# A change to a kernel

A Trainium2 kernel in raw Bass. Each change is traced through the code before it is run; then its result is given, and at the end why.

## The inputs

From the reference program:

~~~python
D_MODEL = 1024
BATCH = 1
SEQ = 512
DEPTH = 2
CHUNK = 64
N_MIXERS = 2
POOL_WINDOWS = (2, 4, 8, 16)
N_POOL_GROUPS = len(POOL_WINDOWS)
POOL_GROUP_DIM = D_MODEL // N_POOL_GROUPS
CONV_WIDTH = 3
D_FF = ((8 * D_MODEL // 3 + 255) // 256) * 256
N_SUB = 3
N_MOD = 3
RMS_EPS = 1e-6
N_POOL_LAYERS = (DEPTH + 1) // 2
N_CONV_LAYERS = DEPTH // 2
DEPTH_2 = 1
GRID_W = 64
CTX_LEN = 256
HEAD_DIM = 128
N_Q_HEADS = 8
N_KV_HEADS = 2
Q_PER_KV = N_Q_HEADS // N_KV_HEADS
Q_BLOCK = 128
ROPE_THETA = 10000.0
GLA_HEADS = 4
GLA_DK = D_MODEL // (2 * GLA_HEADS)
GLA_DV = D_MODEL // GLA_HEADS
GLA_GATE_RANK = 16
GLA_GATE_NORM = 16.0
GLA_CHUNK = 64
D_FF_2 = 4 * D_MODEL
EPS = 1e-6
IN_SIZES = (
    N_KV_HEADS * HEAD_DIM,
    N_KV_HEADS * HEAD_DIM,
    GLA_HEADS * GLA_DK,
    GLA_HEADS * GLA_DV,
    GLA_GATE_RANK,
    GLA_GATE_RANK,
    N_Q_HEADS * HEAD_DIM,
    GLA_HEADS * GLA_DK,
    GLA_HEADS * GLA_DV,
    D_MODEL,
    D_MODEL,
)
N_CTX_GROUPS = 6
def setup_inputs(seed=0):
    out = dict(first_inputs(seed))
    for name, value in second_inputs(seed + 1).items():
        if name != "x":
            out[name + "_2"] = value
    return out
def setup_inputs(seed=0):
    import zlib
    import numpy as np
    out = dict(_drawn_inputs(seed))
    spreads = {}
    factors = {'ctx_2': 3.956,
     'c_ctx_2': 3.236,
     'norm1_2': 8.0,
     'q_norm_2': 8.0,
     'k_norm_2': 8.0,
     'w_gk_fwd_2': 5.098,
     'b_gk_fwd_2': 22.434,
     'w_gk_bwd_2': 4.707,
     'b_gk_bwd_2': 21.472,
     'gla_norm_2': 23.188,
     'norm2_2': 16.267}
    for name, (base, spread) in spreads.items():
        noise = np.random.default_rng([zlib.crc32(name.encode()), seed]).standard_normal(out[name].shape)
        drawn = base * np.exp(spread * noise) if base else spread * noise
        out[name] = jnp.asarray(drawn.astype(out[name].dtype))
    for name, factor in factors.items():
        out[name] = (out[name] * factor).astype(out[name].dtype)
    return out
~~~

## The kernel

This version passes the check below. Parts that the changes do not touch are left out, as marked.

~~~python
from contextlib import ExitStack
import numpy as np
import concourse.bass as bass
from concourse import mybir
P = 128
D = 1024
KD = D // P
T = 512
TC = 256
TA = T + TC
F = 2816
FH = F // P // 2
EPS = 1e-6
POOL_WINDOWS = (2, 4, 8, 16)
CONV_WIDTH = 3
HD = 128
# ... lines 17 to 20 left out
DV = 256
RANK = 16
# ... lines 23 to 36 left out
VEC_COLS = {}
# ... lines 38 to 44 left out
N_GROUPS = 8
N_MODS = 24 * N_GROUPS
IN_UNITS = FH
# ... lines 48 to 50 left out
U_POOL = FFN_UNITS
# ... lines 52 to 56 left out
U_D = U_Q + NQ // 2
U_WO = U_D + 16
# ... lines 59 to 69 left out
def host_tables():
    ident = np.eye(P, dtype=np.float32)
    half = HD // 2
# ... lines 73 to 99 left out
class At:
    def __init__(self, base, i=None, stride=0):
        self.base, self.i, self.stride = base, i, stride
# ... lines 103 to 111 left out
    def half(self):
        return At(self.base // 2, self.i, self.stride // 2)
    @property
    def slot(self):
        return self.base % 2
def wait(eng, sem, at):
    assert at.base > 0 or at.i is None
    if at.base > 0:
        eng.wait_ge(sem, at.v)
def at(n):
    return At(n)
# ... lines 123 to 136 left out
def build(nc, ins, out):
    ctx_ = ExitStack()
    with ctx_:
        def sb(name, shape, dt=F32):
            return ctx_.enter_context(nc.sbuf_tensor(name, shape, dt))
        def psum(name, shape):
            return ctx_.enter_context(nc.psum_tensor(name, shape, F32))
        def sem(name):
            return ctx_.enter_context(nc.semaphore(name))
        W_RAW = [sb(f"w_raw{s}", [P, FULL]) for s in range(2)]
        W_BASE = nc.sbuf_base
        W_HI = [sb(f"w_hi{s}", [P, FULL], F32R) for s in range(2)]
        W_LO = [sb(f"w_lo{s}", [P, FULL], F32R) for s in range(2)]
        X = sb("x_res", [P, KD, T])
        H_HI = sb("h_hi", [P, KD, TA], F32R)
        H_LO = sb("h_lo", [P, KD, TA], F32R)
        IDENT = sb("ident", [P, P])
        ONES_D = sb("ones_d", [P, 2])
        ONES = sb("ones", [P, P])
        ONES_HD = sb("ones_hd", [P, 1])
        EPS_C = sb("eps_c", [P, 1])
        VECS = sb("vecs", [P, NVEC])
        MOD_SUMS = sb("mod_sums", [P, N_MODS + 16])
# ... lines 160 to 166 stand in the diff
        PAD = (W_BASE - nc.sbuf_base) % 512
        if PAD:
            sb("pad", [P, PAD // 4])
        FLEX = sb("flex", [P, FLEX_KB * 256])
        FLEX0 = nc.sbuf_base - FLEX_KB * 1024
        def view(name, kb, shape, dt=F32):
            return nc.alloc_sbuf_tensor_at(name, shape, dt, offset=FLEX0 + int(kb * 1024))
# ... lines 174 to 179 left out
        SA = [view(f"silu_a{s}", 68 + 2 * s, [P, T]) for s in range(2)]
        GT = [view(f"g_t{s}", 72 + 2 * s, [P, T]) for s in range(2)]
        NT = GT + SA
        ZT = [view(f"pool_z{n}", 16 + 4 * n, [P, 4, 2 * P]) for n in range(2)]
        POOL = view("pool_tab", 76, [P, len(POOL_WINDOWS), 2 * P + 16])
        U_T = [view(f"conv_u{s}", 32 + 3 * s, [P, T + 2]) for s in range(2)]
        C_T = [view(f"conv_c{s}", 38 + 2 * s, [P, T]) for s in range(2)]
# ... lines 187 to 193 stand in the diff
        W_GK = view("w_gk", 21.5, [P, 2, P])
        LRT = view("low_rank", 23, [P, TA])
        KQ = view("gla_kq", 26, [P, 2, TA])
        KT, QT = KQ[:, 0, :], KQ[:, 1, 0:T]
        V = view("gla_v", 32, [P, TA // P, DV])
        BB = view("gla_b", 38, [P, 2 * TA + 4])
        B = [BB[:, d * TA:(d + 1) * TA] for d in range(2)]
        T1 = view("gla_t1", 44.25, [P, TA])
        T2 = view("gla_t2", 47.25, [P, TA])
        SG = [view(f"gla_sg{n}", 44.25 + 2 * n, [P, T]) for n in range(2)]
# ... lines 204 to 237 left out
        STAT = sb("stat", [P, 64])
        PS = psum("ps", [P, 8 * T])
        BANK = [PS[:, b * T:(b + 1) * T] for b in range(8)]
# ... lines 241 to 245 left out
        evac_done = sem("evac_done")
# ... lines 247 to 252 left out
        ada_used = [sem(f"ada_used{h}") for h in range(2)]
        mod_read = sem("mod_read")
        mod_done = sem("mod_done")
# ... lines 256 to 263 left out
        sq_made = sem("sq_made")
        sq_summed = sem("sq_summed")
        ms_made = sem("ms_made")
        rt_made = sem("rt_made")
        rs_made = sem("rs_made")
        diag_made = sem("diag_made")
# ... lines 270 to 275 stand in the diff
        pool_out = sem("pool_out")
        pool_added = sem("pool_added")
# ... lines 278 to 281 left out
        cv_3 = sem("cv_3")
        cz_made = sem("cz_made")
# ... lines 284 to 290 stand in the diff
         k_rb, k_x, k_rot, k_cos, k_sin, k_made, vs_made, q_sq, q_rot, q_rt, q_rs, q_sc, q_cos,
         q_sin, q_made, k_hi_made, k_ready, q_sum, q_hi_made, sc_made, mx_made, nb_made, p_exp,
         p_rr, p_norm, p_t, pt_made, pv_made, at_made, a_hi_made, a_ready, sig_made, y_a, y_g,
# ... lines 294 to 300 stand in the diff
            k_diag k_rb k_x k_rot k_cos k_sin k_made vs_made q_sq q_rot q_rt q_rs q_sc q_cos
            q_sin q_made k_hi_made k_ready q_sum q_hi_made sc_made mx_made nb_made p_exp
# ... lines 303 to 306 left out
        def vec(name, n=0):
            return VECS[:, VEC_COLS[name][0] + n:VEC_COLS[name][0] + n + 1]
        def vecs(name, a, b):
            return VECS[:, VEC_COLS[name][0] + a:VEC_COLS[name][0] + b]
        SUMS = KD - 2
        FFN_GROUPS = [(1, 2), (3, 4), (5, 6), (7, 8)]
# ... lines 313 to 319 stand in the diff
            for n in range(4):
                sp.dma_start(X[:, 2 * n:2 * n + 2, :], ins["x"][:, 2 * n:2 * n + 2, :]).then_inc(in_landed[n], 16)
            def unit(u, kt, width, *src):
                wait(sp, lo_done, u - 1)
                dst = W_RAW[u.slot][:, 0:kt * width * len(src)]
                if len(src) == 2:
                    dst = dst.rearrange("p (k g m) -> p k g m", k=kt, g=2)
                    for g in range(2):
                        sp.dma_start(dst[:, :, g, :], src[g]).then_inc(landed[u.slot], 16)
                else:
                    dst = dst.rearrange("p (k m) -> p k m", k=kt)
                    for rows in (slice(0, kt // 2), slice(kt // 2, kt)):
                        sp.dma_start(dst[:, rows, :], src[0][:, rows, :]).then_inc(landed[u.slot], 16)
# ... lines 333 to 360 left out
            each(sp, 4, 0, 0, lambda j: unit(
                j + (U_CONV + 8), KD, 2 * P, w_cin[:, :, 0, bass.ds(j.times(2 * P).v, 2 * P)]))
            each(sp, 4, 0, 2, lambda j: unit(
                j + (U_CONV + 12), KD, 2 * P, w_cout[:, :, bass.ds(j.times(2 * P).v, 2 * P)]))
            ffn(3)
# ... lines 366 to 372 stand in the diff
                for s in range(2):
                    hd, u = At(s - 2, i, 2), At(U_G + 3 * s - 6, i, 6)
# ... lines 375 to 377 left out
                    if s == 0:
                        sp.wait_ge(wgk_zero, 1)
                    head_cols = bass.ds(hd.times(DK).v, DK)
                    sp.wait_ge(pe_done, u.v)
                    sp.dma_start(W_GK[0:RANK, 0, :], ins["w_gk_fwd_2"][0][:, head_cols]).then_inc(wgk_landed, 16)
                    sp.dma_start(W_GK[RANK:2 * RANK, 1, :], ins["w_gk_bwd_2"][0][:, head_cols]).then_inc(wgk_landed, 16)
# ... lines 384 to 415 left out
        def _(pool):
# ... lines 417 to 420 left out
            nc.gpsimd.memset(EPS_C[:], EPS).then_inc(const_ready, 1)
            pool.wait_ge(first_used, 16)
            for n in range(2):
                pool.dma_start(COND[n + 1][:], ins["conds"][n + 1:n + 2, :].broadcast_to([P, D])).then_inc(cond_2_landed, 16)
            pool.dma_start(POOL[:], ins["t_pool"]).then_inc(pool_landed, 16)
            def ada(g, k):
                wait(pool, ada_used[0], k + 8 * (g - 1))
                pool.dma_start(ADA[0][:], ins["ada_t"][:, bass.ds((k + (24 * g - 8)).v, 1), :]).then_inc(ada_landed[0], 16)
                if g < N_GROUPS:
# ... lines 430 to 435 stand in the diff
            pool.wait_ge(evac_done, U_LR)
            nc.gpsimd.memset(W_GK[0:2 * RANK], 0.0).then_inc(wgk_zero, 1)
        @block.scalar
        def _(act):
            def split_hi(u):
                act.wait_ge(landed[u.slot], (u.half().times(32) + 32).v)
                wait(act, pe_done, u - 1)
                n = unit_size(u.base)
                nc.scalar.copy(W_HI[u.slot][:, 0:n], W_RAW[u.slot][:, 0:n]).then_inc(hi_done, 1)
            def squares(r, ready, tiles=range(KD)):
                for k in tiles:
# ... lines 447 to 455 stand in the diff
            def h_hi(r, g, ahead=None):
                for k in range(KD):
                    act.wait_ge(xr_made, KD * r + k + 1)
                    nc.scalar.activation(H_HI[:, k, 0:T], NT[k % 4][:], ACT.Identity,
                                         bias=MODS[:, 24 * g + k:24 * g + k + 1]).then_inc(h_hi_made, 1)
                    if ahead is not None and k == 3:
                        split_hi(at(ahead))
            def after_ffn(f):
                return lambda k: act.wait_ge(evac_done, U_FFN[f] + FFN_UNITS - OUT_UNITS + k + 1)
            def ffn(f):
                for half in range(2):
                    base = U_FFN[f] + half * (IN_UNITS + OUT_UNITS)
                    def in_unit(j):
                        u = j + base
                        if half or j.i is not None or j.base:
                            split_hi(u + 1)
                        act.wait_ge(pe_done, (u + 1).v)
                        wait(act, evac_done, u - 1)
                        nc.scalar.activation(SA[u.slot][:], BANK[2 * u.slot][:], ACT.Silu).then_inc(silu_made, 1)
                        if f == half == 0 and j.i is None and j.base == 1:
# ... lines 476 to 487 stand in the diff
            act.dma_start(VECS[:], ins["vecs"]).then_inc(vec_landed, 16)
# ... lines 489 to 491 left out
            squares(0, lambda k: act.wait_ge(in_landed[k // 2], 16))
            split_hi(at(0))
# ... lines 494 to 526 left out
            def cv_unit(j):
# ... lines 528 to 531 left out
                wait(act, evac_done, u - 1)
                nc.scalar.copy(C_T[u.slot][:], BANK[2 * u.slot][:]).then_inc(cv_c, 1)
            each(act, 8, 2, 0, cv_unit)
            each(act, 4, 0, 0, lambda j: split_hi(j + (U_CONV + 9)))
            each(act, 4, 0, 2, lambda j: split_hi(j + (U_CONV + 13)))
            squares(5, lambda k: act.wait_ge(evac_done, U_CONV + 12 + k // 2 + 1))
# ... lines 538 to 556 stand in the diff
                    e = EL[n % 2]
                    act.wait_ge(lv_d, (hd.times(len(LEVELS)) + (n + 1)).v)
                    nc.scalar.activation(e[:, 0, :], e[:, 0, :], ACT.Exp, scale=-1.0 / 16)
                    nc.scalar.activation(e[:, 1, :], e[:, 1, :], ACT.Exp, scale=1.0 / 16).then_inc(lv_e, 1)
            with act.Fori(0, GH_ // 2) as i:
                for s in range(2):
                    hd, u = At(s, i, 2), At(U_G + 3 * s, i, 6)
                    split_hi(u + 1)
                    for d in range(2):
                        zd = hd.times(2) + (d + 1)
                        bias = VECS[:, bass.ds((hd + VEC_COLS[("b_gk_fwd_2", "b_gk_bwd_2")[d]][0]).v, 1)]
                        act.wait_ge(z_made, zd.v)
# ... lines 569 to 603 left out
            with act.Fori(0, NKV) as kv:
                for ui in range(2):
# ... lines 606 to 617 left out
                    for m in range(2):
                        a = At(2 * ui + m, kv, 4)
                        def exp_p(c):
                            act.wait_ge(nb_made, (a.times(4) + (c + 1)).v)
                            nc.scalar.activation(PP[c % 2][:], WIDE[4 + 2 * (c % 2)], ACT.Exp, bias=STAT[:, 34 + c % 2:35 + c % 2],
                                                 scale=STAT[:, 16 + 4 * m + c:17 + 4 * m + c],
# ... lines 624 to 634 left out
            for k in range(KD):
                nc.scalar.copy(A_HI[:, k, :], AT_T[:, k, :]).then_inc(a_hi_made, 1)
            for k in range(KD):
                nc.scalar.copy(L_HI[:, k, :], O_T[:, k, :]).then_inc(a_hi_made, 1)
# ... lines 639 to 645 left out
                split_hi(u + 2)
            act.wait_ge(evac_done, U_WO)
# ... lines 648 to 656 stand in the diff
                    split_hi(u + 1)
                    act.wait_ge(pe_done, (u + 1).v)
                    act.wait_ge(evac_done, u.v)
                    for m in range(2):
                        nc.scalar.activation(SA[m][:], BANK[2 * u.slot + m][:], ACT.Relu).then_inc(relu_made, 1)
# ... lines 662 to 668 left out
        def _(dve):
# ... lines 670 to 692 left out
            def modulation(g):
# ... lines 694 to 700 left out
                add = nc.vector.tensor_tensor(MODS[:, a:b], MOD_SUMS[:, a:b], VECS[:, a:b], ALU.add)
                if g == 6:
                    add = nc.vector.tensor_tensor(MODS[:, N_MODS:N_MODS + 16], MOD_SUMS[:, N_MODS:N_MODS + 16],
# ... lines 704 to 714 left out
                if g < N_GROUPS:
                    gain = vecs("norm_g", 8 * g, 8 * g + 8) if g < 6 else vecs(("norm1_2", "norm2_2")[g - 6], 0, 8)
                    last = nc.vector.scalar_tensor_tensor(GAIN[:, 8 * g:8 * g + 8], MODS[:, 24 * g + 8:24 * g + 16], 1.0,
                                                          gain, ALU.add, ALU.mult)
                    if g == 6:
                        last = nc.vector.scalar_tensor_tensor(GAIN[:, 64:72], MODS[:, N_MODS + 8:N_MODS + 16], 1.0, gain, ALU.add, ALU.mult)
                last.then_inc(mod_done, 1)
            def square_sums(r, tiles=range(KD)):
                sq = SA if r == 7 else GT
                for k in tiles:
                    if k == 1:
                        dve.wait_ge(sq_made, KD * r + 2)
                        nc.vector.tensor_tensor(SSQ[:], sq[0][:], sq[1][:], ALU.add).then_inc(sq_summed, 1)
                    elif 2 <= k < KD - 1:
# ... lines 729 to 734 stand in the diff
                dve.wait_ge(rs_made, r + 1)
                if r == 0:
                    dve.wait_ge(tab_landed, 16)
                nc.vector.tensor_tensor(DIAG[:], IDENT[:].rearrange("p (c t) -> p c t", c=1).broadcast_to([P, 4, P]),
                                        RSTD4[:, 0:4].rearrange("p (c t) -> p c t", t=1).broadcast_to([P, 4, P]), ALU.mult).then_inc(diag_made, 1)
            def normed(r, k, dst, gain):
                if k == 0:
                    dve.wait_ge(rb_made, r + 1)
                nc.vector.scalar_tensor_tensor(dst, X[:, k, :], gain, BANK[5][:], ALU.mult, ALU.mult).then_inc(xr_made, 1)
            def norm_split(r, g, ahead=None, tiles=range(KD)):
                def lo(k):
# ... lines 746 to 754 stand in the diff
                    normed(r, k, NT[k % 4][:], GAIN[:, 8 * g + k:8 * g + k + 1])
                    if k >= 1:
                        lo(k - 1)
                    if ahead is not None and k == 5:
                        split_lo(at(ahead))
                lo(KD - 1)
# ... lines 761 to 764 left out
            def ffn(f):
                for half in range(2):
# ... lines 767 to 769 left out
                    def in_unit(j):
# ... lines 771 to 773 left out
                        if j.i is not None:
                            ada(g, j - 2)
                        dve.wait_ge(silu_made, (q + 1).v)
                        nc.vector.tensor_tensor(GT[u.slot][:], SA[u.slot][:], BANK[2 * u.slot + 1][:], ALU.mult).then_inc(evac_done, 1)
                        dve.wait_ge(evac_done, (u + 1).v)
                        tile = lambda b: b[:, bass.ds(j.v, 1), :].rearrange("p a t -> p (a t)")
# ... lines 780 to 785 stand in the diff
                        split_lo(u + 1)
                        if m.i is None and m.base == 0:
# ... lines 788 to 797 stand in the diff
                if n % 2 == 0:
                    dve.wait_ge(first_landed[n // 2], 16)
                mod_column(ADA_FIRST[n // 2][:, n % 2, :], 0, at(n)).then_inc(first_used, 1)
                if n % 2:
                    square_sums(0, (n // 2,))
            split_lo(at(0))
# ... lines 804 to 842 left out
            def b_unit(j):
# ... lines 844 to 846 left out
                for a in range(2):
# ... lines 848 to 858 left out
                    nc.vector.tensor_tensor(tile(Z_LO), GT[a][:], tile(Z_HI).bitcast(F32), ALU.subtract).then_inc(z_ready, 1)
            each(dve, 4, 0, 0, b_unit)
            def out_pair(j):
                u = j + (U_CONV + 12)
                split_lo(u + 1)
                if j.i is None and j.base == 3:
                    square_sums(5, range(6))
                dve.wait_ge(pe_done, (u + 1).v)
                for a in range(2):
                    last = add_branch(j.times(2) + a, BANK[2 * u.slot + a], 4)
                last.then_inc(evac_done, 1)
# ... lines 870 to 909 stand in the diff
                zd = hd.times(2) + (d + 1)
                b = B[d]
                bx = b[:, 0:T].rearrange("p (c t) -> p c t", c=NC_)
                dve.wait_ge(z_out, zd.v)
                nc.vector.scalar_tensor_tensor(T2[:], T1[:], -1.0, T1[:], ALU.mult, ALU.min).then_inc(z_min, 1)
                dve.wait_ge(z_ln, zd.v)
                nc.vector.scalar_tensor_tensor(T1[:], T1[:], 0.0, T2[:], ALU.min, ALU.subtract).then_inc(g_made, 1)
                dve.wait_ge(g_made, zd.v)
                if d == 0:
                    nc.vector.tensor_tensor_scan(b[:, 0:T], KEEP[:], T1[:, 0:T], 0.0, ALU.mult, ALU.add)
                    nc.vector.tensor_tensor_scan(b[:, T:TA], KEEP[:, 0:TC], T1[:, T:TA], 0.0, ALU.min, ALU.add).then_inc(b_made, 1)
# ... lines 921 to 1053 left out
            with dve.Fori(0, NKV) as kv:
                for ui in range(2):
# ... lines 1056 to 1080 left out
                    for m in range(2):
                        a = At(2 * ui + m, kv, 4)
                        def bias(c):
# ... lines 1084 to 1110 left out
            with dve.Fori(0, KD) as i:
# ... lines 1112 to 1121 left out
                nc.vector.tensor_tensor(y, y, SGB[1][:], ALU.add).then_inc(evac_done, 1)
            for k in range(KD):
                dve.wait_ge(y_hi_made, k + 1)
                nc.vector.tensor_tensor(H_LO[:, k, 0:T], Y[:, k, :], H_HI[:, k, 0:T].bitcast(F32), ALU.subtract).then_inc(y_ready, 1)
            def out_pair(j):
# ... lines 1127 to 1139 stand in the diff
                    split_lo(u + 1)
                    for m in range(2):
# ... lines 1142 to 1144 left out
                        mul = nc.vector.tensor_tensor(GT[m][:], SA[m][:], BANK[2 * u.slot + m], ALU.mult)
# ... lines 1146 to 1166 left out
        def _(pe):
            def products(u, kt, tiles, rhs_hi, rhs_lo, ready=None, banks=None, cols=T, bank_cols=0, first=True):
# ... lines 1169 to 1174 left out
                lo = W_LO[u.slot][:, 0:n].rearrange("p (k m) -> p k m", k=kt)
                for k in range(kt):
                    if ready:
                        ready(k)
                    for m in range(tiles):
                        dst = banks[m][:, bank_cols:bank_cols + cols]
# ... lines 1181 to 1183 left out
                        last = pe.matmul(dst, lo[:, k, c], rhs_hi(k), start=False, stop=(k == kt - 1))
# ... lines 1185 to 1187 left out
            def norm(r):
                pe.wait_ge(sq_summed, SUMS * (r + 1))
# ... lines 1190 to 1196 stand in the diff
                pe.wait_ge(diag_made, r + 1)
                pe.matmul(BANK[5][:], ONES[:], DIAG[:].rearrange("p c t -> p (c t)"), start=True, stop=True).then_inc(rb_made, 1)
            def ffn(f):
                for half in range(2):
                    base = U_FFN[f] + half * (IN_UNITS + OUT_UNITS)
                    q0 = (2 * f + half) * FH
                    pe.wait_ge(lo_done, base + 1)
                    if half == 0:
                        pe.wait_ge(h_ready, H_BASE[FFN_NORM[f]] + 1)
                    def in_unit(j):
                        ready = None
# ... lines 1208 to 1213 stand in the diff
                        products(m + (base + IN_UNITS), FH, 1, h_part(G_HI), h_part(G_LO), ready).then_inc(pe_done, 1)
                    each(pe, OUT_UNITS, 2, 2, out_unit)
            pe.wait_ge(const_ready, 3)
            norm(0)
            ffn(0)
            norm(1)
            pe.wait_ge(lo_done, U_POOL + 1)
            hi = W_HI[U_POOL % 2][:].rearrange("p (g k m) -> p g k m", g=4, k=2)
            lo = W_LO[U_POOL % 2][:].rearrange("p (g k m) -> p g k m", g=4, k=2)
            def by_token(gi):
                pe.wait_ge(h_ready, H_BASE[1] + 2 * gi + 2)
                if gi >= 2:
                    pe.wait_ge(zt_made, 2 * gi - 2)
                for c in range(NC_):
                    dst = BANK[2 * (gi % 2) + c // 2][:, 2 * P * (c % 2):2 * P * (c % 2 + 1)]
# ... lines 1229 to 1234 left out
            def pooled(gi):
# ... lines 1236 to 1240 left out
                for a in range(2):
                    dst, m = BANK[4 + 3 * a], slice(a * P, (a + 1) * P)
# ... lines 1243 to 1260 left out
            def cv_unit(j):
                ready = (lambda k: pe.wait_ge(h_ready, H_BASE[4] + k + 1)) if j.base == 0 else None
                products(j + U_CONV, KD, 2, h_part(H_HI), h_part(H_LO), ready).then_inc(pe_done, 1)
            each(pe, 8, 2, 0, cv_unit)
            each(pe, 4, 0, 0, lambda j: products(j + (U_CONV + 8), KD, 2, h_part(H_HI), h_part(H_LO)).then_inc(pe_done, 1))
            def out_pair(j):
                ready = (lambda k: pe.wait_ge(z_ready, k + 1)) if j.base == 0 else None
                products(j + (U_CONV + 12), KD, 2, h_part(Z_HI), h_part(Z_LO), ready).then_inc(pe_done, 1)
# ... lines 1269 to 1285 stand in the diff
                return pe.matmul(dst, a_lo, b_hi, start=False, stop=last)
            def ctx_products(u, cols, width, dst):
                hi = W_HI[u.slot][:, 0:KD * width].rearrange("p (k m) -> p k m", k=KD)
                lo = W_LO[u.slot][:, 0:KD * width].rearrange("p (k m) -> p k m", k=KD)
                for k in range(KD):
                    last = exact(dst, hi[:, k, cols], lo[:, k, cols], H_HI[:, k, T:TA], H_LO[:, k, T:TA], k == 0, k == KD - 1)
                return last
            def token_products(u, banks):
                pe.wait_ge(lo_done, (u + 1).v)
                wait(pe, evac_done, u - 1)
                hi = W_HI[u.slot][:].rearrange("p (k m) -> p k m", k=KD)
                lo = W_LO[u.slot][:].rearrange("p (k m) -> p k m", k=KD)
                for t in range(TA // P):
                    dst = banks[t // 2][:, DV * (t % 2):DV * (t % 2 + 1)]
                    for k in range(KD):
                        last = exact(dst, H_HI[:, k, t * P:(t + 1) * P], H_LO[:, k, t * P:(t + 1) * P], hi[:, k, :], lo[:, k, :], k == 0, k == KD - 1)
                return last
            u = at(U_LR)
            r = slice(0, 2 * RANK)
            pe.wait_ge(lo_done, U_LR + 1)
# ... lines 1306 to 1313 stand in the diff
                for s in range(2):
                    hd, u = At(s, i, 2), At(U_G + 3 * s, i, 6)
                    pa, pb = 2 * (s % 2), 2 * ((s + 1) % 2)
                    products(u, KD, 2, h_part(H_HI), h_part(H_LO))
                    ctx_products(u, slice(0, P), 2 * P, BANK[4 + pa // 2][:, 0:TC]).then_inc(pe_done, 1)
                    def gate_z(d):
                        for a, b in ((0, T), (T, TA)):
                            last = pe.matmul(PS[:, 6 * T + a:6 * T + b], W_GK[0:2 * RANK, d, :], LRT[0:2 * RANK, a:b], start=True, stop=True)
                        last.then_inc(z_made, 1)
# ... lines 1323 to 1359 left out
                    for e in range(2):
                        ee = slice(e * P, (e + 1) * P)
                        for c in range(NC_):
                            cc = slice(c * CH, (c + 1) * CH)
                            dst = BANK[pb + e][:, cc]
# ... lines 1365 to 1388 left out
            for h in range(NKV):
                for t in range(6):
                    dst = BANK[6 + h][:, t * P:(t + 1) * P] if t < 4 else BANK[0][:, TC * h + (t - 4) * P:TC * h + (t - 3) * P]
# ... lines 1392 to 1447 left out
            with pe.Fori(0, KD) as i:
# ... lines 1449 to 1454 left out
                lo = W_LO[u.slot][:].rearrange("p (k m) -> p k m", k=KD)
                for m, (x_hi, x_lo) in enumerate(((A_HI, A_LO), (L_HI, L_LO))):
                    mm = slice(m * P, (m + 1) * P)
                    for k in range(KD):
                        pe.wait_ge(a_ready, KD * m + k + 1)
                        last = exact(BANK[2 + m], hi[:, k, mm], lo[:, k, mm], x_hi[:, k, :], x_lo[:, k, :], k == 0, k == KD - 1)
                last.then_inc(pe_done, 1)
            def out_pair(j):
# ... lines 1463 to 1472 stand in the diff
                    products(q.times(8) + (U_MLP + 4 + j), KD, 2, h_part(G_HI), h_part(G_LO), ready).then_inc(pe_done, 1)
            with pe.Fori(0, 3) as i:
                quarter(At(0, i, 1))
            quarter(at(3))
# ... lines 1477 to 1501 left out
~~~

## The check

Each version is built for the chip and then run in the instruction-level simulator with its race detector on. The run must end, and the outputs must be finite and agree with the reference within bounds. A version can fail by a data race, a semaphore race, a deadlock, NaN or inf, wrong values, a read of memory that it has not written, or a refusal by the build. The simulator fills memory that was never written with NaN and refuses most reads of bytes that still belong to an earlier tile.

## Change 1, to the kernel above

~~~diff
--- before.py
+++ after.py
@@ -160,7 +160,7 @@
         MODS = sb("mods", [P, N_MODS + 16])
         GAIN = sb("gain", [P, 9 * KD])
         GATE = sb("gate", [P, 8 * KD])
-        RSTD4 = sb("rstd4", [P, 12])
+        RSTD4 = sb("rstd4", [P, 32])
         DIAG = sb("diag", [P, 4, P])
         SSQ = sb("ssq", [P, T])
         FLEX_KB = 86
@@ -187,7 +187,12 @@
         CV = view("conv_out", 16, [P, KD, T])
         Z_HI = view("z_hi", 0, [P, KD, T], F32R)
         Z_LO = view("z_lo", 16, [P, KD, T], F32R)
-        C_X = view("ctx_t", 8, [P, KD, TC])
+        C_X = view("ctx_t", 48, [P, KD, TC])
+        C_SQ = [view(f"ctx_sq{n}", 76 + n, [P, TC]) for n in range(4)]
+        C_N = [view(f"ctx_n{n}", 80 + n, [P, TC]) for n in range(4)]
+        C_SUM = view("ctx_sum", 56, [P, TC])
+        SSQ_2 = view("final_ssq", 84, [P, T])
+        DIAG_2 = view("final_diag", 76, [P, 4, P])
         O_T = view("gla_out", 0, [P, KD, T])
         MASKS = view("masks", 16, [P, len(LEVELS), P], I32)
         KEEP = view("keep", 19.5, [P, T])
@@ -270,6 +275,13 @@
         rb_made = sem("rb_made")
         xr_made = sem("xr_made")
         h_hi_made = sem("h_hi_made")
+        sq2_made = sem("sq2_made")
+        sq2_summed = sem("sq2_summed")
+        fin_made = sem("fin_made")
+        diag2_made = sem("diag2_made")
+        rb2_made = sem("rb2_made")
+        x_made = sem("x_made")
+        gain_made = sem("gain_made")
         h_ready = sem("h_ready")
         pool_mm = sem("pool_mm")
         zt_made = sem("zt_made")
@@ -284,7 +296,7 @@
         z_hi_made = sem("z_hi_made")
         z_ready = sem("z_ready")
         (c_landed, csq_made, csq_summed, cms_made, crt_made, crs_made, cdiag_made,
-         crb_made, cxr_made, ch_made, tab2_landed, wgk_zero, wgk_landed, z_made, z_out, z_min,
+         crb_made, cxr_made, tab2_landed, wgk_zero, wgk_landed, z_made, z_out, z_min,
          z_exp, z_ln, g_made, b_made, kd_arg, kd_e, eb_made, kd_made, qb_made, kdt_t, kdt_made,
          sp_made, st_made, lv_d, lv_e, lv_k, lv_mm, lv_cp, dg_mm, dg_made, o_mm, o_cp, o_sq, o_ms,
          o_rt, o_rs, o_diag, o_rb, o_xr, o_done, tab3_landed, k_raw, k_sq, k_ms, k_rt, k_rs, k_diag,
@@ -294,7 +306,7 @@
          y_hi_made, y_ready, relu_made, m_hi_made, m_ready) = (
          sem(n) for n in """
             c_landed csq_made csq_summed cms_made crt_made crs_made
-            cdiag_made crb_made cxr_made ch_made tab2_landed wgk_zero wgk_landed z_made
+            cdiag_made crb_made cxr_made tab2_landed wgk_zero wgk_landed z_made
             z_out z_min z_exp z_ln g_made b_made kd_arg kd_e eb_made kd_made qb_made kdt_t
             kdt_made sp_made st_made lv_d lv_e lv_k lv_mm lv_cp dg_mm dg_made o_mm o_cp o_sq
             o_ms o_rt o_rs o_diag o_rb o_xr o_done tab3_landed k_raw k_sq k_ms k_rt k_rs
@@ -313,7 +325,8 @@
         FFN_NORM = [0, 2, 3, 5]
         FFN_NEXT = [1, 3, 4, 6]
         EARLY = {OUT_UNITS - 2: range(5), OUT_UNITS - 1: (5, 6)}
-        H_BASE = {0: 0, 1: 8, 2: 16, 3: 24, 4: 32, 5: 40, 7: 48, 8: 64}
+        H_BASE = {0: 0, 1: 8, 2: 16, 3: 24, 4: 32, 5: 40, 6: 56, 7: 64}
+        H_CTX = 48
         block = ctx_.enter_context(nc.Block())
         @block.sync
         def _(sp):
@@ -366,7 +379,6 @@
             w2 = ins["w_in_2"][0].rearrange("(k p) m -> p k m", p=P)
             unit(at(U_LR), KD, 2 * RANK, w2[:, :, C_LR:C_LR + 2 * RANK])
             sp.wait_ge(evac_done, U_LR)
-            sp.dma_start(C_X[:], ins["ctx_2"]).then_inc(c_landed, 16)
             sp.dma_start(MASKS[:], ins["t_masks"]).then_inc(tab2_landed, 16)
             sp.dma_start(KEEP[:], ins["t_keep"]).then_inc(tab2_landed, 16)
             with sp.Fori(1, GH_ // 2 + 1) as i:
@@ -430,6 +442,9 @@
                     wait(pool, ada_used[1], k + 8 * (g - 1))
                     pool.dma_start(ADA[1][:], ins["ada_t"][:, bass.ds((k.times(2) + 24 * g).v, 2), :]).then_inc(ada_landed[1], 16)
             for g in range(1, N_GROUPS + 1):
+                if g == N_GROUPS:
+                    pool.wait_ge(ada_used[1], 8 * (N_GROUPS - 1))
+                    pool.dma_start(C_X[:], ins["ctx_2"]).then_inc(c_landed, 16)
                 ada(g, at(0))
                 with pool.Fori(0, 7) as i:
                     ada(g, At(1, i, 1))
@@ -447,9 +462,27 @@
                     ready(k)
                     if k >= 2:
                         act.wait_ge(sq_summed, SUMS * r + max(k - 2, 1))
-                    nc.scalar.activation((SA if r == 7 else GT)[k % 2][:], X[:, k, :], ACT.Square).then_inc(sq_made, 1)
+                    nc.scalar.activation(GT[k % 2][:], X[:, k, :], ACT.Square).then_inc(sq_made, 1)
                 if KD - 1 in tiles:
-                    nc.scalar.activation(RSTD4[:, 8:9], EPS_C[:], ACT.Sqrt)
+                    nc.scalar.activation(RSTD4[:, 16:17], EPS_C[:], ACT.Sqrt)
+            def final_squares(ready, tiles):
+                for k in tiles:
+                    ready(k)
+                    if k >= 2:
+                        act.wait_ge(sq2_summed, max(k - 2, 1))
+                    nc.scalar.activation(SA[k % 2][:], X[:, k, :], ACT.Square, scale=vec("final_g", k)).then_inc(sq2_made, 1)
+            def ctx_squares():
+                act.wait_ge(c_landed, 16)
+                for k in range(KD):
+                    wait(act, csq_summed, at(k - 3))
+                    nc.scalar.activation(C_SQ[k % 4][:], C_X[:, k, :], ACT.Square).then_inc(csq_made, 1)
+            def ctx_root():
+                act.wait_ge(cms_made, 1)
+                nc.scalar.activation(STAT[:, 0:2], BANK[7][:, 0:2], ACT.Sqrt, bias=EPS_C[:]).then_inc(crt_made, 1)
+            def ctx_h_hi(tiles):
+                for k in tiles:
+                    act.wait_ge(cxr_made, k + 1)
+                    nc.scalar.activation(H_HI[:, k, T:TA], C_N[k % 4][:], ACT.Identity, bias=MODS[:, N_MODS + k:N_MODS + k + 1]).then_inc(h_hi_made, 1)
             def root(r):
                 act.wait_ge(ms_made, r + 1)
                 nc.scalar.activation(RSTD4[:, 4:8], BANK[6][:, 0:4], ACT.Sqrt, bias=EPS_C[:]).then_inc(rt_made, 1)
@@ -476,12 +509,22 @@
                             act.wait_ge(cond_2_landed, 32)
                             for n in range(2):
                                 nc.scalar.activation(COND[n + 1][:], COND[n + 1][:], ACT.Silu).then_inc(cond_ready, 1)
+                        if f == 3 and half and j.i is None and j.base == 0:
+                            ctx_squares()
+                        if f == 3 and half and j.i is None and j.base == 1:
+                            ctx_root()
                     def out_unit(m):
                         split_hi(m + (base + IN_UNITS + 1))
+                        if f == 3 and half and m.i is None and m.base < 2:
+                            ctx_h_hi(range(4 * m.base, 4 * m.base + 4))
                         if half and m.i is None and m.base >= OUT_UNITS - 2:
                             squares(FFN_NEXT[f], after_ffn(f), EARLY[m.base])
+                            if f == 3:
+                                final_squares(after_ffn(f), EARLY[m.base])
                     each(act, IN_UNITS, 2, 1, in_unit)
                     each(act, OUT_UNITS, 2, 2, out_unit)
+                if f == 3:
+                    final_squares(after_ffn(f), (KD - 1,))
                 squares(FFN_NEXT[f], after_ffn(f), (KD - 1,))
             act.dma_start(COND[0][:], ins["conds"][0:1, :].broadcast_to([P, D])).then_inc(cond_landed, 16)
             act.dma_start(IDENT[:], ins["t_ident"]).then_inc(tab_landed, 16)
@@ -538,19 +581,9 @@
             root(5)
             h_hi(5, 5, U_FFN[3] + 1)
             ffn(3)
-            root(6)
-            squares(7, lambda k: act.wait_ge(xr_made, KD * 6 + k + 1))
-            root(7)
-            h_hi(7, 6)
-            act.wait_ge(c_landed, 16)
-            for k in range(KD):
-                wait(act, csq_summed, at(k - 1))
-                nc.scalar.activation(SG[k % 2][:, 0:TC], C_X[:, k, :], ACT.Square).then_inc(csq_made, 1)
-            act.wait_ge(cms_made, 1)
-            nc.scalar.activation(STAT[:, 0:2], BANK[7][:, 0:2], ACT.Sqrt, bias=EPS_C[:]).then_inc(crt_made, 1)
-            for k in range(KD):
-                act.wait_ge(ch_made, k + 1)
-                nc.scalar.copy(H_HI[:, k, T:TA], SG[k % 2][:, 0:TC]).then_inc(h_hi_made, 1)
+            act.wait_ge(fin_made, 2)
+            nc.scalar.activation(RSTD4[:, 8:16], RSTD4[:, 20:28], ACT.Sqrt).then_inc(rt_made, 1)
+            h_hi(6, 6)
             split_hi(at(U_LR + 1))
             def gla_levels(hd):
                 for n in range(len(LEVELS)):
@@ -648,9 +681,9 @@
             for k in range(KD):
                 nc.scalar.copy(H_HI[:, k, 0:T], Y[:, k, :]).then_inc(y_hi_made, 1)
             each(act, 4, 0, 2, lambda j: split_hi(j + (U_WO + 1)))
-            squares(8, lambda k: act.wait_ge(evac_done, U_WO + k // 2 + 1))
-            root(8)
-            h_hi(8, 7)
+            squares(7, lambda k: act.wait_ge(evac_done, U_WO + k // 2 + 1))
+            root(7)
+            h_hi(7, 7)
             def quarter(q, last=False):
                 for j in range(4):
                     u = q.times(8) + (U_MLP + j)
@@ -729,6 +762,43 @@
                         dve.wait_ge(sq_made, KD * r + k + 1)
                         dve.wait_ge(sq_summed, SUMS * r + k - 1)
                         nc.vector.tensor_tensor(SSQ[:], SSQ[:], sq[k % 2][:], ALU.add).then_inc(sq_summed, 1)
+            def final_sums(tiles):
+                for k in tiles:
+                    if k == 1:
+                        dve.wait_ge(sq2_made, 2)
+                        nc.vector.tensor_tensor(SSQ_2[:], SA[0][:], SA[1][:], ALU.add).then_inc(sq2_summed, 1)
+                    elif 2 <= k < KD - 1:
+                        dve.wait_ge(sq2_made, k + 1)
+                        dve.wait_ge(sq2_summed, k - 1)
+                        nc.vector.tensor_tensor(SSQ_2[:], SSQ_2[:], SA[k % 2][:], ALU.add).then_inc(sq2_summed, 1)
+            def ctx_sums():
+                for k in range(KD):
+                    dve.wait_ge(csq_made, k + 1)
+                    if k == 0:
+                        nc.vector.tensor_copy(C_SUM[:], C_SQ[0][:]).then_inc(csq_summed, 1)
+                    else:
+                        dve.wait_ge(csq_summed, k)
+                        nc.vector.tensor_tensor(C_SUM[:], C_SUM[:], C_SQ[k % 4][:], ALU.add).then_inc(csq_summed, 1)
+            def ctx_diag():
+                dve.wait_ge(crt_made, 1)
+                nc.vector.reciprocal(STAT[:, 2:4], STAT[:, 0:2]).then_inc(crs_made, 1)
+                dve.wait_ge(crs_made, 1)
+                for c in range(2):
+                    nc.vector.tensor_scalar(DIAG[:, c, :], IDENT[:], STAT[:, 2 + c:3 + c], None, ALU.mult).then_inc(cdiag_made, 1)
+            def ctx_split(tiles):
+                def lo(k):
+                    dve.wait_ge(h_hi_made, H_CTX + k + 1)
+                    nc.vector.scalar_tensor_tensor(H_LO[:, k, T:TA], C_N[k % 4][:], MODS[:, N_MODS + k:N_MODS + k + 1],
+                                                   H_HI[:, k, T:TA].bitcast(F32), ALU.add, ALU.subtract).then_inc(h_ready, 1)
+                dve.wait_ge(crb_made, 1)
+                for k in tiles:
+                    if k >= 4:
+                        dve.wait_ge(h_ready, H_CTX + k - 3)
+                    nc.vector.scalar_tensor_tensor(C_N[k % 4][:], C_X[:, k, :], GAIN[:, 64 + k:65 + k], BANK[4][:, 0:TC],
+                                                   ALU.mult, ALU.mult).then_inc(cxr_made, 1)
+                    if k > tiles[0]:
+                        lo(k - 1)
+                lo(tiles[-1])
             def rstd_diag(r):
                 dve.wait_ge(rt_made, r + 1)
                 nc.vector.reciprocal(RSTD4[:, 0:4], RSTD4[:, 4:8]).then_inc(rs_made, 1)
@@ -746,9 +816,10 @@
                     dve.wait_ge(h_hi_made, H_BASE[r] + k + 1)
                     nc.vector.scalar_tensor_tensor(H_LO[:, k, 0:T], NT[k % 4][:], MODS[:, 24 * g + k:24 * g + k + 1],
                                                    H_HI[:, k, 0:T].bitcast(F32), ALU.add, ALU.subtract).then_inc(h_ready, 1)
-                square_sums(r, tiles)
-                rstd_diag(r)
-                dve.wait_ge(mod_done, g + 1)
+                if r != 6:
+                    square_sums(r, tiles)
+                    rstd_diag(r)
+                    dve.wait_ge(mod_done, g + 1)
                 for k in range(KD):
                     if k >= 4:
                         dve.wait_ge(h_ready, H_BASE[r] + k - 3)
@@ -780,6 +851,10 @@
                         nc.vector.tensor_copy(tile(G_HI), GT[u.slot][:]).then_inc(g_hi_made, 1)
                         dve.wait_ge(g_hi_made, (q + 1).v)
                         nc.vector.tensor_tensor(tile(G_LO), GT[u.slot][:], tile(G_HI).bitcast(F32), ALU.subtract).then_inc(g_ready, 1)
+                        if f == 3 and half and j.i is None and j.base == 0:
+                            ctx_sums()
+                        if f == 3 and half and j.i is None and j.base == 1:
+                            ctx_diag()
                     each(dve, IN_UNITS, 2, 1, in_unit)
                     def out_unit(m):
                         u = m + (base + IN_UNITS)
@@ -788,10 +863,14 @@
                             modulation(g)
                         if half and m.i is None and m.base >= OUT_UNITS - 2:
                             square_sums(FFN_NEXT[f], EARLY[m.base])
+                            if f == 3:
+                                final_sums(EARLY[m.base])
                         dve.wait_ge(pe_done, (u + 1).v)
                         if m.i is None and m.base == 0:
                             dve.wait_ge(mod_done, g + 1)
                         add_branch(m, BANK[2 * u.slot], FFN_NORM[f]).then_inc(evac_done, 1)
+                        if f == 3 and half and m.i is None and m.base < 2:
+                            ctx_split(range(4 * m.base, 4 * m.base + 4))
                     each(dve, OUT_UNITS, 2, 2, out_unit)
             dve.wait_ge(cond_ready, 1)
             for n in range(16):
@@ -870,40 +949,28 @@
             each(dve, 4, 0, 2, out_pair)
             norm_split(5, 5, U_FFN[3] + 1, (6, 7))
             ffn(3)
-            rstd_diag(6)
+            nc.vector.tensor_tensor(GAIN[:, 48:56], GAIN[:, 48:56], vecs("final_g", 0, 8), ALU.mult).then_inc(gain_made, 1)
+            dve.wait_ge(ms_made, 7)
+            nc.vector.tensor_scalar(RSTD4[:, 20:24], BANK[6][:, 0:4], EPS, None, ALU.add).then_inc(fin_made, 1)
+            dve.wait_ge(fin_made, 1)
+            nc.vector.scalar_tensor_tensor(RSTD4[:, 24:28], RSTD4[:, 20:24], EPS, BANK[6][:, 4:8], ALU.mult, ALU.add).then_inc(fin_made, 1)
+            dve.wait_ge(rt_made, 7)
+            nc.vector.reciprocal(RSTD4[:, 0:8], RSTD4[:, 8:16]).then_inc(rs_made, 1)
+            dve.wait_ge(rs_made, 7)
+            diagonals = lambda c: (IDENT[:].rearrange("p (c t) -> p c t", c=1).broadcast_to([P, 4, P]),
+                                   RSTD4[:, c:c + 4].rearrange("p (c t) -> p c t", t=1).broadcast_to([P, 4, P]), ALU.mult)
+            nc.vector.tensor_tensor(DIAG[:], *diagonals(4)).then_inc(diag_made, 1)
+            nc.vector.tensor_tensor(DIAG_2[:], *diagonals(0)).then_inc(diag2_made, 1)
+            dve.wait_ge(gain_made, 1)
+            norm_split(6, 6)
+            dve.wait_ge(rb2_made, 1)
             for k in range(KD):
-                normed(6, k, X[:, k, :], vec("final_g", k))
-            norm_split(7, 6)
-            for k in range(KD):
-                dve.wait_ge(csq_made, k + 1)
-                if k == 0:
-                    nc.vector.tensor_copy(SSQ[:, 0:TC], SG[0][:, 0:TC]).then_inc(csq_summed, 1)
-                else:
-                    dve.wait_ge(csq_summed, k)
-                    nc.vector.tensor_tensor(SSQ[:, 0:TC], SSQ[:, 0:TC], SG[k % 2][:, 0:TC], ALU.add).then_inc(csq_summed, 1)
-            dve.wait_ge(crt_made, 1)
-            nc.vector.reciprocal(STAT[:, 2:4], STAT[:, 0:2]).then_inc(crs_made, 1)
-            dve.wait_ge(crs_made, 1)
-            for c in range(2):
-                nc.vector.tensor_scalar(DIAG[:, c, :], IDENT[:], STAT[:, 2 + c:3 + c], None, ALU.mult).then_inc(cdiag_made, 1)
-            dve.wait_ge(crb_made, 1)
-            def ctx_lo(k):
-                dve.wait_ge(h_hi_made, H_BASE[7] + KD + k + 1)
-                nc.vector.tensor_tensor(H_LO[:, k, T:TA], SG[k % 2][:, 0:TC], H_HI[:, k, T:TA].bitcast(F32),
-                                        ALU.subtract).then_inc(h_ready, 1)
-            for k in range(KD):
-                nc.vector.tensor_tensor(GT[k % 2][:, 0:TC], C_X[:, k, :], BANK[6][:, 0:TC], ALU.mult).then_inc(cxr_made, 1)
-                dve.wait_ge(cxr_made, k + 1)
-                nc.vector.tensor_scalar(SG[k % 2][:, 0:TC], GT[k % 2][:, 0:TC], GAIN[:, 64 + k:65 + k],
-                                        MODS[:, 192 + k:193 + k], ALU.mult, ALU.add).then_inc(ch_made, 1)
-                if k >= 1:
-                    ctx_lo(k - 1)
-            ctx_lo(KD - 1)
+                nc.vector.scalar_tensor_tensor(X[:, k, :], X[:, k, :], vec("final_g", k), BANK[6][:], ALU.mult, ALU.mult).then_inc(x_made, 1)
             split_lo(at(U_LR + 1))
             dve.wait_ge(pe_done, U_LR + 1)
             lb = U_LR % 2
             nc.vector.tensor_copy(LRT[0:2 * RANK, 0:T], BANK[2 * lb][0:2 * RANK, :])
-            nc.vector.tensor_copy(LRT[0:2 * RANK, T:TA], BANK[4 + lb][0:2 * RANK, 0:TC]).then_inc(evac_done, 1)
+            nc.vector.tensor_copy(LRT[0:2 * RANK, T:TA], BANK[7][0:2 * RANK, 0:TC]).then_inc(evac_done, 1)
             t2x = T2[:, 0:T].rearrange("p (c t) -> p c t", c=NC_)
             am = AM[:].rearrange("p (c t) -> p c t", c=NC_)
             def decays(hd, d):
@@ -1127,13 +1194,13 @@
                 u = j + U_WO
                 split_lo(u + 1)
                 if j.i is None and j.base == 3:
-                    square_sums(8, range(6))
+                    square_sums(7, range(6))
                 dve.wait_ge(pe_done, (u + 1).v)
                 for a in range(2):
                     last = add_branch(j.times(2) + a, BANK[2 * u.slot + a], 6)
                 last.then_inc(evac_done, 1)
             each(dve, 4, 0, 2, out_pair)
-            norm_split(8, 7, None, (6, 7))
+            norm_split(7, 7, None, (6, 7))
             def quarter(q, last_one=False):
                 for j in range(4):
                     u = q.times(8) + (U_MLP + j)
@@ -1190,7 +1257,7 @@
                 for c in range(4):
                     pe.matmul(BANK[6][:, c:c + 1], SSQ[:, c * P:(c + 1) * P], ONES_D[:, 0:1], start=(c == 0), stop=False)
                 pe.wait_ge(sq_made, KD * (r + 1))
-                sq = (SA if r == 7 else GT)[(KD - 1) % 2]
+                sq = GT[(KD - 1) % 2]
                 for c in range(4):
                     last = pe.matmul(BANK[6][:, c:c + 1], sq[:, c * P:(c + 1) * P], ONES_D[:, 0:1], start=False, stop=(c == 3))
                 last.then_inc(ms_made, 1)
@@ -1208,6 +1275,16 @@
                         if half == 0 and j.base == 0 :
                             ready = lambda k: pe.wait_ge(h_ready, H_BASE[FFN_NORM[f]] + k + 1)
                         products(j + base, KD, 2, h_part(H_HI), h_part(H_LO), ready).then_inc(pe_done, 1)
+                        if f == 3 and half and j.i is None and j.base == 1:
+                            pe.wait_ge(csq_summed, KD)
+                            for c in range(2):
+                                last = pe.matmul(BANK[7][:, c:c + 1], C_SUM[:, c * P:(c + 1) * P], ONES_D[:, 0:1], start=True, stop=True)
+                            last.then_inc(cms_made, 1)
+                        if f == 3 and half and j.i is None and j.base == IN_UNITS - 1:
+                            pe.wait_ge(cdiag_made, 2)
+                            for c in range(2):
+                                last = pe.matmul(BANK[4][:, c * P:(c + 1) * P], ONES[:], DIAG[:, c, :], start=True, stop=True)
+                            last.then_inc(crb_made, 1)
                     each(pe, IN_UNITS, 2, 1, in_unit)
                     def out_unit(m):
                         ready = (lambda k: pe.wait_ge(g_ready, q0 + k + 1)) if m.base == 0 else None
@@ -1269,17 +1346,21 @@
             each(pe, 4, 0, 2, out_pair)
             norm(5)
             ffn(3)
-            norm(6)
-            norm(7)
-            pe.wait_ge(csq_summed, KD)
-            for c in range(2):
-                last = pe.matmul(BANK[7][:, c:c + 1], SSQ[:, c * P:(c + 1) * P], ONES_D[:, 0:1], start=True, stop=True)
-            last.then_inc(cms_made, 1)
-            pe.wait_ge(cdiag_made, 2)
-            for c in range(2):
-                last = pe.matmul(BANK[6][:, c * P:(c + 1) * P], ONES[:], DIAG[:, c, :], start=True, stop=True)
-            last.then_inc(crb_made, 1)
-            pe.wait_ge(h_ready, H_BASE[7] + 2 * KD)
+            pe.wait_ge(sq_summed, SUMS * 7)
+            pe.wait_ge(sq2_summed, SUMS)
+            for n, ssq in enumerate((SSQ, SSQ_2)):
+                for c in range(4):
+                    pe.matmul(BANK[6][:, 4 * n + c:4 * n + c + 1], ssq[:, c * P:(c + 1) * P], ONES_D[:, 0:1], start=(n == 0 and c == 0), stop=False)
+            pe.wait_ge(sq2_made, KD)
+            pe.wait_ge(sq_made, KD * 7)
+            for n, sq in ((1, SA[1]), (0, GT[1])):
+                for c in range(4):
+                    last = pe.matmul(BANK[6][:, 4 * n + c:4 * n + c + 1], sq[:, c * P:(c + 1) * P], ONES_D[:, 0:1], start=False, stop=(n == 0 and c == 3))
+            last.then_inc(ms_made, 1)
+            pe.wait_ge(diag_made, 7)
+            pe.matmul(BANK[5][:], ONES[:], DIAG[:].rearrange("p c t -> p (c t)"), start=True, stop=True).then_inc(rb_made, 1)
+            pe.wait_ge(diag2_made, 1)
+            pe.matmul(BANK[6][:], ONES[:], DIAG_2[:].rearrange("p c t -> p (c t)"), start=True, stop=True).then_inc(rb2_made, 1)
             def exact(dst, a_hi, a_lo, b_hi, b_lo, first, last):
                 pe.matmul(dst, a_hi, b_hi, start=first, stop=False)
                 pe.matmul(dst, a_hi, b_lo, start=False, stop=False)
@@ -1306,8 +1387,9 @@
             pe.wait_ge(evac_done, U_LR)
             hi = W_HI[u.slot][:, 0:KD * 2 * RANK].rearrange("p (k m) -> p k m", k=KD)
             lo = W_LO[u.slot][:, 0:KD * 2 * RANK].rearrange("p (k m) -> p k m", k=KD)
-            for dst, a, b in ((BANK[2 * u.slot][r, :], 0, T), (BANK[4 + u.slot][r, 0:TC], T, TA)):
+            for dst, a, b in ((BANK[7][r, 0:TC], T, TA), (BANK[2 * u.slot][r, :], 0, T)):
                 for k in range(KD):
+                    pe.wait_ge(h_ready, H_BASE[6] + k + 1 if a == 0 else H_CTX + KD)
                     last = exact(dst, hi[:, k, :], lo[:, k, :], H_HI[:, k, a:b], H_LO[:, k, a:b], k == 0, k == KD - 1)
             last.then_inc(pe_done, 1)
             with pe.Fori(0, GH_ // 2) as i:
@@ -1463,10 +1545,10 @@
                 ready = (lambda k: pe.wait_ge(y_ready, k + 1)) if j.base == 0 else None
                 products(j + U_WO, KD, 2, h_part(H_HI), h_part(H_LO), ready).then_inc(pe_done, 1)
             each(pe, 4, 0, 2, out_pair)
-            norm(8)
+            norm(7)
             def quarter(q):
                 for j in range(4):
-                    ready = (lambda k: pe.wait_ge(h_ready, H_BASE[8] + k + 1)) if j == 0 else None
+                    ready = (lambda k: pe.wait_ge(h_ready, H_BASE[7] + k + 1)) if j == 0 else None
                     products(q.times(8) + (U_MLP + j), KD, 2, h_part(H_HI), h_part(H_LO), ready).then_inc(pe_done, 1)
                 for j in range(4):
                     ready = (lambda k: pe.wait_ge(m_ready, (q.times(8) + (k + 1)).v)) if j == 0 else None
~~~

### Trace

1. Hunks in order.
- RSTD4 grows from 12 to 32 columns.
- C_X moves to FLEX 48 KB. New views: C_SQ 76-80, C_N 80-84, C_SUM 56-57, SSQ_2 84-86, DIAG_2 76-78.
- Seven semaphores are added and `ch_made` is removed.
- H_BASE loses 8, gains 6: 56 and 7: 64, with H_CTX = 48.
- The `ctx_2` load moves from the sync queue to the gpsimd queue, before group 8.
- Scalar: `squares` always writes GT. `final_squares` and the context helpers are new, and norms 6, 7, 8 become 6 (fused) and 7.
- Vector: `final_sums`, `ctx_sums`, `ctx_diag`, `ctx_split`, a fused final/next norm, `norm_split` skipping its head for r = 6, and LRT read from BANK[7].
- Tensor: `norm` always uses GT, context matmuls go into BANK[7] and BANK[4] during ffn(3), a double norm lands in BANK[6], and the low-rank order changes.

2. Space. RSTD4 adds 80 bytes per partition. SSQ_2 ends at 84 + 2 = 86 KB, exactly FLEX_KB. C_X is 8·256·4 = 8 KB, so 48-56. The views of lines 174-179 are not printed, so the neighbours of C_X and C_SUM (ADA, COND) cannot be placed. The load waits for `ada_used[1]` at 56 = 8·7, all uses of ADA[1], which fits a C_X laid over ADA[1].

3. Do the h counters line up? Norms 0 to 5 give 48. The context adds 8, and `ctx_split` waits for h_hi_made at 48+k+1. Norm 6 starts at 56, with `h_hi(6, 6)` following the context copies on the scalar engine and `norm_split` waiting for H_BASE[6]+k+1. Norm 7 starts at 64. All agree.

4. Other counters at norm 6. `xr_made` runs 48 to 56, and `h_hi` waits for KD*6+k+1. `sq_made` reaches 56 and `sq_summed` 42 = SUMS*7. ms, rt, rs, diag and rb each reach 7. Then norm 7 uses sq_made 57 to 64, sq_summed 43 to 48, and 8 for the rest. The old norm 8 needed 9 everywhere, and its callers now all pass 7.

5. Can ffn(3) second half deadlock? Scalar unit 0 finishes Silu, then `ctx_squares` waits for c_landed and, for k=4, csq_summed at 1. Vector reaches `ctx_sums` after its unit 0, which needs only that Silu. Tensor waits for csq_summed 8 after the products of unit 1, then gives cms_made. Scalar `ctx_root` and vector `ctx_diag` follow their unit 1, and tensor waits for cdiag_made only at unit 10. At out unit 0 scalar does split_hi first, then waits for cxr_made. Vector does split_lo and add_branch, then `ctx_split`. No cycle is formed.

6. C_SQ reuse: the square for k=4 waits for csq_summed ≥ 1, so slot 0 has been read. C_N reuse: k=4 waits for h_ready at 49, the low part of k=0. Both reuses are ordered.

7. PSUM. The ffn products use banks 0 to 3. BANK[7] columns 0-1 come from two single matmuls with start set. The second clears bits, not data, as the Trainium skill's PSUM page states, so column 0 survives. BANK[4] works likewise. In BANK[6] only the first of the eight columns starts, the others find clear bits and overwrite, and later matmuls add. The vector reads of BANK[6] are ordered by ms_made, and the DIAG_2 matmul follows diag2_made, after those reads.

8. Fused arithmetic. RSTD4[20:24] = m1+eps and [24:28] = eps(m1+eps)+m2, where m2 uses x·final_g. The roots go to 8:16 and the reciprocals to 0:8. Columns 4:8 give the combined factor for BANK[5] and 0:4 the final one for BANK[6]. GAIN group 6 is multiplied by final_g and waited for by gain_made. X is rewritten on vector after every `normed` read. The algebra holds.

9. The renumbering touches a condition on r. Who still tests r == 7? The old kernel had three places: scalar `(SA if r == 7 else GT)`, tensor `(SA if r == 7 else GT)`, and vector `sq = SA if r == 7 else GT` in `square_sums`. The diff changes the first two to GT. The third stands in the printed lines just before the 729 hunk and no hunk alters it. Formerly the post-attention norm was 8, so it took GT in all three places.

10. Follow norm 7 now. Scalar k=0 and k=1 write squares into GT[0] and GT[1], raising sq_made to 58. Vector runs `square_sums(7, range(6))`: at k=1 it waits for 58 and computes SSQ = SA[0] + SA[1], not GT. At k=2 it waits for 59 and adds SA[0] again; k=3 adds SA[1]; k=6, through `norm_split(7, 7, None, (6, 7))`, adds SA[0]. The result is 4·SA[0] + 3·SA[1] of old bytes at 68-72 KB. Nothing puts this norm's squares there.

11. Does anything stop first? The counts still match, so no hang. GT[k%2] is rewritten after sq_summed, and tensor reads GT[1] after sq_made 64. SA's bytes were written long before (`final_squares` at least, perhaps a GLA or attention view from lines 204-237, which are left out). With no new writer alongside, no race is visible.

12. Effect: tensor forms the mean from that SSQ plus the single correct square k=7. The inverse root for all 512 tokens is therefore unrelated to X. It scales H for the entire last MLP, with norm2_2 enlarged 16.267 times, and the gated result enters the output. If the old bytes are signed, a negative mean could give NaN in the Sqrt. The printed lines do not show which bytes these are. Old squares or small values give finite results.

13. Low-rank block: tensor takes the context part into BANK[7] after h_ready 56, then the token part per k with 56+k+1. Vector copies from BANK[7] after pe_done. This agrees.

14. Weighing. The certain fault is the untouched `sq = SA if r == 7 else GT`, met on every schedule once norm 7 runs. It yields a wrong RMS factor in the last MLP. Wrong finite values are the likeliest sign, with NaN from a negative mean the second possibility. The fused norm and the context work close as far as printed.

Verdict before the run: it gives wrong values (chance of passing: 3 in 100).

### Result

The version read memory that it had not written, or went out of bounds.

~~~text
RuntimeError: Attempt to read data for sbuf tensor silu_a0_66 (id: 47) accessed memory that's potentially conflicting with
  - l_hi_142 (line 173, 
~~~

## Trying a fix

Steps 9 and 10 found this fault: `square_sums(7, range(6))` still picks `SA`. The message refuses a read of `silu_a0_66`, which is `SA[0]` at 68 KB, conflicting with `l_hi_142`; the list is cut there. The repair must make norm 7 sum `GT`, where its squares lie.

~~~diff
--- before.py
+++ after.py
@@ -754,5 +754,5 @@
                 last.then_inc(mod_done, 1)
             def square_sums(r, tiles=range(KD)):
-                sq = SA if r == 7 else GT
+                sq = GT
                 for k in tiles:
                     if k == 1:
~~~

With `sq = GT` the vector sums read what `squares(7, ...)` writes, as the scalar and tensor engines already do, and no caller needs `SA` for a norm's squares. No count or space total moves. `final_sums` names `SA` itself. The run reached the last norm, so earlier reads were legal; a wrong value in the fused norm or the context part could still have been hidden. Chance of passing: 88 in 100.

The patched version passed the check.

The run confirms that the patch cures the fault: the vector sums now read the buffer that the scalar and tensor engines use for norm 7. The patched version was not run on a chip. It gives up no overlap and no part of the change, and the printed code shows no other place to mend. The run passed the whole version; it proves no single hunk of the fused norm or the context part alone.

## Why change 1 failed

The rule that decides the case is the check's own: most reads through one tile of bytes that still belong to an earlier tile are refused, this read by the vector engine among them. Before the change the post-attention norm was 8, so the test `r == 7` gave it `GT` on all three engines.

A chip does not check ownership. By the code it would sum `4·SA[0] + 3·SA[1]` of foreign data and scale the last MLP wrongly (not run).

The trace in hindsight. Steps 9 and 10 found the real line, and the recount holds: `SA[0]` enters at k = 1, 2, 4, 6 and `SA[1]` at k = 1, 3, 5. The error is in steps 11 and 12. Step 11 asked "Does anything stop first?" and tested only counters and races. It called `SA` bytes "written long before" and took them as readable, although step 10 had said "Nothing puts this norm's squares there".

The check refuses "most reads of bytes that still belong to an earlier tile", and the `SA` views sit in `FLEX`, which is reused stage by stage. Step 11 itself named a possible GLA or attention view there. Under that rule, that possibility means a refusal at the first `tensor_tensor`, before any mean is formed. Step 12 then weighed finite values against NaN in the root, a point the run never reached. Step 14 ranked effects at the output above the earlier refusal. The offset of `L_HI` is not printed, but the ownership rule and the missing writer of `SA` for this norm were.

To carry over. When norms are renumbered, check every `r ==` test on all engines that share the buffer. If one reads a view whose bytes another view has written since the last write through that name, expect the simulator's ownership refusal before wrong values.
